# A change to a kernel

A Trainium2 kernel in raw Bass. Each change is traced through the code before it is run; then its result is given, and at the end why.

## The inputs

From the reference program:

~~~python
D_MODEL = 1024
BATCH = 1
SEQ = 256
DEPTH = 4
N_MIXERS = 3
N_MEM = 256
GRID_W = 64
HEAD_DIM = 64
ROPE_THETA = 10000.0
LN_EPS = 1e-5
RMS_EPS = 1e-6
MASK_VALUE = -1e30
FNET_GROUPS = 4
GQA_Q_HEADS = D_MODEL // HEAD_DIM
GQA_KV_HEADS = GQA_Q_HEADS // 4
Q_BLOCK = 128
DIL_PAIRS = ((128, 1), (512, 4), (2048, 16))
DIL_GROUPS = len(DIL_PAIRS)
DIL_HEADS = D_MODEL // HEAD_DIM
DIL_WIDTH = DIL_GROUPS * DIL_HEADS * HEAD_DIM
MEM_HEADS = 4
MEM_WIDTH = MEM_HEADS * HEAD_DIM
BRANCH_WIDTH = D_MODEL
INNER = BRANCH_WIDTH + MEM_WIDTH
TAIL = INNER + MEM_WIDTH
COLS_A = TAIL
COLS_B = GQA_Q_HEADS * HEAD_DIM + 2 * GQA_KV_HEADS * HEAD_DIM + TAIL
COLS_C = 3 * DIL_WIDTH + TAIL
N_LAYERS_A = (DEPTH + 2) // 3
N_LAYERS_B = (DEPTH + 1) // 3
N_LAYERS_C = DEPTH // 3
DEEPNORM_ALPHA = (2.0 * DEPTH) ** 0.25
DEEPNORM_BETA = (8.0 * DEPTH) ** -0.25
DEPTH_2 = 2
CHUNK = 128
D_MIX = D_MODEL
GMLP_HEADS = 4
GMLP_HEAD_DIM = 64
GMLP_W = GMLP_HEADS * GMLP_HEAD_DIM
SSD_HEADS = 6
def setup_inputs(seed=0):
    out = dict(first_inputs(seed))
    for name, value in second_inputs(seed + 1).items():
        if name != "x":
            out[name + "_2"] = value
    return out
def setup_inputs(seed=0):
    import zlib
    import numpy as np
    out = dict(_drawn_inputs(seed))
    spreads = {}
    factors = {'mem': 2.999,
     'w_mem_kv': 2.778,
     'q_norm_g': 8.0,
     'k_norm_g': 8.0,
     'gmlp_v_norm_g_2': 21.351,
     'gmlp_b_s_2': 8.0,
     'ssd_conv_b_2': 2.865,
     'ssd_norm_g_2': 4.023,
     'mla_q_norm_g_2': 8.0,
     'mla_kv_norm_g_2': 8.0,
     'final_norm_g_2': 22.465,
     'norm_mlp_g_2': 2.864}
    for name, (base, spread) in spreads.items():
        noise = np.random.default_rng([zlib.crc32(name.encode()), seed]).standard_normal(out[name].shape)
        drawn = base * np.exp(spread * noise) if base else spread * noise
        out[name] = __import__('jax').numpy.asarray(drawn.astype(out[name].dtype))
    for name, factor in factors.items():
        out[name] = (out[name] * factor).astype(out[name].dtype)
    return out
~~~

## The kernel

This version passes the check below. Parts that the changes do not touch are left out, as marked.

~~~python
from contextlib import ExitStack
import numpy as np
import concourse.bass as bass
from concourse import mybir
F32 = mybir.dt.float32
F32R = mybir.dt.float32r
I32 = mybir.dt.int32
ACT = mybir.ActivationFunctionType
ALU = mybir.AluOpType
AX = mybir.AxisListType
P = 128
S = 256
NB = S // P
D = 1024
KT = D // P
DH = 64
N_MEM = 256
MASKED = -1e30
BIG = 3.0e38
# ... lines 20 to 25 left out
PROBS = 4
HEADS_AHEAD = PROBS - 1
KV_HEADS = HEADS // 4
ALPHA = 8.0 ** 0.25
# ... lines 30 to 32 left out
SSD_H = 6
SSD_W = SSD_H * DH
XBC = SSD_W + 256
Q_RANK = 384
# ... lines 37 to 41 left out
C_UV, C_Z, C_XBC = 0, UV, UV + SSD_W
C_DT = C_XBC + XBC
C_CKV = C_DT + SSD_H + Q_RANK
DTQ = SSD_H + Q_RANK
KVR = KV_RANK + M_ROPE
HALF = GW // 2 + 1
RAW_SLOTS = 3
SPLIT_SLOTS = 3
# ... lines 50 to 101 left out
def build(nc, A, out):
    _, n_kept = constants()
    with ExitStack() as ctx:
# ... lines 105 to 109 left out
        h_hi = sb("h_hi", [P, KT, S], F32R)
        h_lo = sb("h_lo", [P, KT, S], F32R)
# ... lines 112 to 125 left out
        masked = sb("masked", [P, 2, 512])
        prob = sb("prob", [P, PROBS, 512])
        probT = sb("probT", [P, 2, 512])
        split_t = sb("split_t", [P, 2, 512])
# ... lines 130 to 132 left out
        bank = [ctx.enter_context(nc.psum_tensor(f"bank{i}", [P, 512], F32)) for i in range(8)]
# ... lines 134 to 136 left out
        ident = K("ident")
        class Steps:
            def __init__(self, name):
                self.sem = ctx.enter_context(nc.semaphore(name))
                self.order, self.made, self.unit = {}, 0, {}
                every.append(self)
            def at(self, key):
                return self.order.setdefault(key, len(self.order) + 1)
            def after(self, key):
                return self.sem, self.at(key)
            def next(self, key):
                self.made += 1
                assert self.at(key) == self.made, (key, self.at(key), self.made)
                self.unit[key] = len(units) - 1
                return 1
        every = []
        product_done = Steps("product_done")
        act_read = Steps("act_read")
        dve_read = Steps("dve_read")
        tiles_read = Steps("tiles_read")
        tiles_scaled = Steps("tiles_scaled")
# ... lines 158 to 162 left out
        tables_rounded = Steps("tables_rounded")
        tables_split = Steps("tables_split")
# ... lines 165 to 171 stand in the diff
        h_rounded = Steps("h_rounded")
        h_ready = Steps("h_ready")
# ... lines 174 to 220 left out
        left = {}
# ... lines 222 to 260 left out
        cqt = view(7936, NB, DTQ)
# ... lines 262 to 273 left out
        mkvT = gate[:, 4:10, :]
        conv = prob[:, :, :].rearrange("p a b -> p (a b)")[:, 0:1280].rearrange("p (t s) -> p t s", t=5)
# ... lines 276 to 281 stand in the diff
        a_neg = row[:, 652:664].rearrange("p (l h) -> p l h", l=2)
        d_skip = row[:, 664:676].rearrange("p (l h) -> p l h", l=2)
        def ln_cols(i):
            if i == 0:
                return col_a[:, 0:8], col_a[:, 8:16]
            return col_a[:, 16 + 8 * (i - 1):24 + 8 * (i - 1)], col_a[:, 48 + 8 * (i - 1):56 + 8 * (i - 1)]
        col_at, n_b = {}, 0
        for nm, n in (("mix", 8), ("mlp", 8), ("conv_w", 20), ("conv_b", 5), ("cq", 3), ("ckv", 2), ("ssd", 3), ("bs", 4)):
            col_at[nm] = (n_b, n)
            n_b += 2 * n
        assert n_b == N_COL_B
        def col(nm, l):
# ... lines 294 to 300 stand in the diff
        block = ctx.enter_context(nc.Block())
        def rows_of(w, k0, kts, c0, n):
            return w[k0:k0 + kts * P, c0:c0 + n].rearrange("(k p) n -> p k n", p=P), kts, n
        LAYERS = [("a", 0), ("b", 0), ("c", 0), ("a", 1)]
        LAYER_NAMES = [f"{k}{j}" for k, j in LAYERS] + [("d0", "mix")]
        BY_SCALAR = [(0, 0), (0, 1), (1, 1)]
# ... lines 307 to 317 left out
        C_BANK = {}
# ... lines 319 to 338 left out
        A_GATE_BANK, A_SPECTRUM_BANK = (2, 5, 1, 2, 7), (0, 4, 6, 7)
        B_PAIRS = [("m", p) for p in range(2)] + [("h", p) for p in range(8)]
        B_OUT_BANK, B_TURN_BANK = 7, (3, 6)
        B_CHUNK_BANK = ((2, 3), (0, 2), (0, 1))
# ... lines 343 to 349 left out
        def _(pe):
            def unit(source):
# ... lines 352 to 360 left out
            def hT(k, b=None):
# ... lines 362 to 378 left out
            def feature_major(key, b, source, act, reader=act_read, hidden=None, between=None):
# ... lines 380 to 384 left out
                _, kts, n = source
                tiles = n // P
                step = kts if hidden is None else 2
                for k0 in range(0, kts, step):
                    if hidden is not None:
                        pe.wait_ge(h_ready.sem, h_ready.at((hidden, k0 // 2)))
                    for m in range(tiles):
                        for k in range(k0, k0 + step):
                            i = mm3(o[:, m * S:(m + 1) * S], [a[:, k, m * P:(m + 1) * P] for a in w], act(k),
                                    k + m == 0, k == kts - 1 and m == tiles - 1)
                    if between is not None and k0 == 0:
# ... lines 396 to 402 stand in the diff
                    left[banks[b]] = reader.after(keys[b])
                o = [bank[banks[b]] for b in range(NB)]
                k0 = 0
                for s, source in enumerate(sources):
                    u, w = unit(source)
                    _, kts, n = source
                    step = kts if hidden is None else 2
                    for k2, b in [(k2, b) for k2 in range(0, kts, step) for b in range(NB)]:
                        last_unit = s == len(sources) - 1
                        for k in range(k2, k2 + step):
                            if hidden is not None and b == 0 and k % 2 == 0:
# ... lines 414 to 425 stand in the diff
                if b in left:
                    pe.wait_ge(*left[b])
                left[b] = reader.after(key)
# ... lines 429 to 432 left out
            def hidden_from_rows(L, b0):
                for b in range(NB):
                    for j in range(4):
                        if b == 0:
                            pe.wait_ge(rows_normal.sem, rows_normal.at((L, 0, j // 2)))
                            if b0 + j in left:
                                pe.wait_ge(*left[b0 + j])
                            left[b0 + j] = tiles_read.after((L, "zt", j))
                        elif j < 2:
                            pe.wait_ge(rows_normal_v.sem, rows_normal_v.at(L))
                        else:
                            pe.wait_ge(rows_normal.sem, rows_normal.at((L, 1, 1)))
                        for m in range(2):
                            k = 2 * j + m
                            i = nc.tensor.transpose(bank[b0 + j][:, m * S + b * P:m * S + (b + 1) * P], z[:, b, k * P:(k + 1) * P], ident)
                        if b == NB - 1:
                            i.then_inc(product_done.sem, product_done.next((L, "zt", j)))
            def turn_rows(L, b, js=range(4)):
# ... lines 451 to 457 stand in the diff
                        pe.wait_ge(*left[n_b])
                    left[n_b] = (tiles_scaled if b == 0 and j != 1 else tiles_read).after((L, "zt", b, j))
# ... lines 460 to 465 stand in the diff
                    if banks[b] in left:
                        pe.wait_ge(*left[banks[b]])
                    left[banks[b]] = reader.after(keys[b])
                    for kh in range(2):
# ... lines 470 to 472 left out
                        for k in range(4):
                            if k % 2 == 0:
                                pe.wait_ge(h_ready.sem, h_ready.at((L, b, 2 * kh + k // 2)))
                            m = mm3(bank[banks[b]][:, :], hT(4 * kh + k, b), (hi[:, k, :], lo[:, k, :]), kh + k == 0, kh == 1 and k == 3)
                        if kh == 1:
                            m.then_inc(product_done.sem, product_done.next(keys[b]))
                            unit_done[u] = keys[b]
                        elif b == 1:
                            m.then_inc(product_done.sem, product_done.next(("unit", u)))
# ... lines 482 to 484 left out
            def stream_tiles(L, added, n):
                for j in (2 * n, 2 * n + 1):
                    if 4 + j in left:
                        pe.wait_ge(*left[4 + j])
                    left[4 + j] = tiles_read.after((L, "zt", j))
                    for b in range(NB):
                        pe.wait_ge(dve_read.sem, dve_read.at((*added, n, b)))
                        for m in range(2):
                            k = 2 * j + m
                            i = nc.tensor.transpose(bank[4 + j][:, m * S + b * P:m * S + (b + 1) * P], x[:, b, k * P:(k + 1) * P], ident)
                    i.then_inc(product_done.sem, product_done.next((L, "zt", j)))
            def residual(L, n, bs=range(NB)):
# ... lines 497 to 510 stand in the diff
                for b in bs:
                    for k in range(kts):
# ... lines 513 to 520 stand in the diff
                        m.then_inc(product_done.sem, product_done.next(("unit", u)))
                unit_done[u] = (L, "wo", n, NB - 1) if k0 == 4 else ("unit", u)
            pe.wait_ge(ident_loaded, 16)
# ... lines 524 to 545 left out
            for li, (kind, j) in enumerate(LAYERS):
# ... lines 547 to 554 left out
                if kind == "a":
                    w = A["w_in_a"][j]
                    def spectrum():
# ... lines 558 to 560 left out
                        for g, b in [(g, b) for g in range(4) for b in range(NB)] if j == 0 else [(g, b) for b in range(NB) for g in range(4)]:
                            n_b = f1_bank(j, g, b)
# ... lines 563 to 637 left out
                    gate_product(2)
                    tokens(3)
# ... lines 640 to 645 stand in the diff
                    residual(L, 1)
                    out_unit(L, li, 1, 8, 2)
                    out_unit(L, li, 1, 0, 4)
                elif kind == "b":
                    w = A["w_in_b"][0]
                    def half_chunk(c, kh):
                        banks = B_CHUNK_BANK[c]
                        u, (hi, lo) = unit(rows_of(w, kh * 512, 4, c * 512, 512))
                        for b in range(NB):
                            if kh == 0:
                                if banks[b] in left:
                                    pe.wait_ge(*left[banks[b]])
# ... lines 658 to 663 left out
                                m.then_inc(product_done.sem, product_done.next(("unit", u)))
# ... lines 665 to 794 left out
                                m.then_inc(product_done.sem, product_done.next(("unit", u)))
# ... lines 796 to 810 left out
                                m.then_inc(product_done.sem, product_done.next(("unit", u)))
# ... lines 812 to 827 left out
                                    pe.wait_ge(act_read.sem, act_read.at((L, "xt", p // 2, g, t)))
# ... lines 829 to 947 left out
                if li < len(LAYERS) - 1:
                    for b in range(NB):
# ... lines 950 to 985 stand in the diff
                    u, ws = open_unit[L, nm, kh]
                    for b in bs:
# ... lines 988 to 991 left out
                        if kh == 1:
                            i.then_inc(product_done.sem, product_done.next((L, nm, b)))
                        elif b == NB - 1:
                            i.then_inc(product_done.sem, product_done.next(("unit", u)))
# ... lines 996 to 1005 left out
                        pe.wait_ge(row_scales.sem, row_scales.at(((L, "mix"), b)))
# ... lines 1007 to 1012 left out
                        pe.wait_ge(latent_normal.sem, latent_normal.at((L, "cq" if t < 2 else "ck", b)))
# ... lines 1014 to 1124 left out
                def turned(p):
                    for h in (2 * p, 2 * p + 1):
                        pe.wait_ge(probs_normal.sem, probs_normal.at((L, h)))
                        transposes((L, "t", h), MLA_TURN_BANK[h % 2], [prob[:, h % PROBS, k * P:(k + 1) * P] for k in range(3)], act_read)
# ... lines 1129 to 1143 left out
                def mix_out(n, kh, bs=range(NB)):
# ... lines 1145 to 1153 left out
                    for k, b in steps:
# ... lines 1155 to 1160 left out
                        if kh == 1 and k == 3:
                            i.then_inc(product_done.sem, product_done.next((L, "wo", n, b)))
                        elif k == 3 and b == NB - 1:
                            i.then_inc(product_done.sem, product_done.next(("unit", u)))
                    unit_done[u] = (L, "wo", n, NB - 1) if kh == 1 else ("unit", u)
# ... lines 1166 to 1172 stand in the diff
                turn_latents(0)
                turn_latents(1)
# ... lines 1175 to 1220 left out
                def up(e):
                    for u in range(2):
                        feature_major((L, "up", e, u), (2 * e + u) % 4,
                                      rows_of(A["mlp_w1_2"][l], 0, KT, (2 * e + u) * 256, 256), hT,
                                      hidden=(L, "mlp") if e + u == 0 else None,
                                      between=(lambda: stream_tiles((L, "mlp"), (L, "wo"), 1)) if e + u == 0 else None)
# ... lines 1227 to 1298 left out
        def _(act):
# ... lines 1300 to 1305 left out
            def round_weights(key, ahead=SPLIT_SLOTS):
                for u in range(w_rounded.made, min(N_UNITS, product_done.unit[key] + 1 + ahead)):
                    round_unit(u)
            def evac(key, dst, src, func=ACT.Copy, scale=1.0, bias=0.0, ahead=SPLIT_SLOTS):
                round_weights(key, ahead)
                act.wait_ge(product_done.sem, product_done.at(key))
                args = {} if func == ACT.Copy else {"bias": bias}
                nc.scalar.activation(dst, src, func, scale=scale, **args).then_inc(act_read.sem, act_read.next(key))
            def flat2(a):
                return a.rearrange("p a b -> p (a b)")
            def hidden_hi(L, nxt, tiles, tiles_there):
                for j in range(4):
                    act.wait_ge(tiles_there.sem, tiles_there.at((L, "zt", j)))
                    nc.scalar.activation(flat2(h_hi[:, 2 * j:2 * j + 2, :]), tiles[:, j % 2, :], ACT.Copy)\
                        .then_inc(h_rounded.sem, h_rounded.next((nxt, j)))
# ... lines 1321 to 1323 left out
                act.wait_ge(there.sem, there.made if there is tiles_scaled else there.at((L, "zt", b, j)))
                nc.scalar.activation(h_hi[:, 2 * j:2 * j + 2, b * P:(b + 1) * P], tile_slot(j), ACT.Copy).then_inc(h_rounded.sem, h_rounded.next((nxt, b, j)))
            def normal_rows(L, b, n):
                act.wait_ge(row_stats.sem, row_stats.at((L, b)))
                nc.scalar.activation(z[:, b, n * 512:(n + 1) * 512], bank[2 * n + b][:, :], ACT.Identity,
                                     scale=S_(8 + b, 1), bias=S_(10 + b, 1)).then_inc(rows_normal.sem, rows_normal.next((L, b, n)))
# ... lines 1330 to 1335 left out
                    act.wait_ge(product_done.sem, product_done.at((L, "zt", 0, j)))
# ... lines 1337 to 1340 left out
                    ins.then_inc(tiles_scaled.sem, tiles_scaled.next((L, "zt", 0, j)))
# ... lines 1342 to 1365 left out
            for li, (kind, j) in enumerate(LAYERS):
# ... lines 1367 to 1479 left out
                else:
# ... lines 1481 to 1566 left out
                    nc.scalar.activation(flat2(gate[:, 8:10, :]), flat2(gate[:, 8:10, :]), ACT.Silu).then_inc(gate_ready.sem, gate_ready.next((L, "early")))
# ... lines 1568 to 1572 left out
                    nc.scalar.activation(flat2(gate[:, 4:6, :]), bank[2][:, :], ACT.Silu).then_inc(gate_read.sem, gate_read.next((L, "gate", 2)))
# ... lines 1574 to 1578 left out
                        pair_scaled(q)
                        if q == C_TAIL + 1:
                            gate_raw(3, 2)
# ... lines 1582 to 1594 stand in the diff
                    act.wait_ge(square_sum.sem, square_sum.made)
                nc.scalar.activation(squares, a, ACT.Square, accum_out=total).then_inc(square_sum.sem, square_sum.next(key))
            def half_squares(L, key, b, n):
                cols = slice(n * 512, (n + 1) * 512)
                row_squares(z[:, b, cols], x[:, b, cols], S_(2 * b + n, 1), (L, key, b, n))
# ... lines 1600 to 1610 stand in the diff
                else:
                    round_weights(("d0", "dn", 1, 0), SPLIT_SLOTS - 1)
                    hidden_hi((L, "mix"), (L, "mix"), split_t, tiles_read)
# ... lines 1614 to 1618 left out
                def half_chunk_read(nm, b, dst, src, func, scale=1.0):
                    evac((L, nm, b), dst, src, func, scale=scale, ahead=2 + b)
# ... lines 1621 to 1623 left out
                def pair_exp(p):
                    for h in (2 * p, 2 * p + 1):
# ... lines 1626 to 1628 left out
                        for b, (c0, c1) in enumerate(((0, P), (P, P + S))):
# ... lines 1630 to 1633 left out
                            nc.scalar.activation(prob[:, h % PROBS, c0:c1], masked[:, h % 2, c0:c1], ACT.Exp, scale=-1.0,
                                                        bias=S_(16 + 4 * (h % PROBS) + b, 1), accum_out=S_(32 + 4 * (h % PROBS) + b, 1)).then_inc(exp_done.sem, exp_done.next((L, h, b)))
# ... lines 1636 to 1647 left out
                def latent_squares(nm, a, c0, n, s0):
                    for b in range(NB):
                        act.wait_ge(act_read.sem, act_read.at((L, nm, b)))
# ... lines 1651 to 1657 stand in the diff
                for b in range(NB):
                    half_chunk_read("ck", b, ckt[:, b, :], bank[CK_BANK[b]][:, 0:KVR], ACT.Identity, S_(8 + b, 1))
# ... lines 1660 to 1668 left out
                for n in range(2):
                    for b in range(NB):
# ... lines 1671 to 1674 left out
                        nc.scalar.activation(kvtok[:, b, n * 384:(n + 1) * 384].rearrange("p (h d) -> p h d", h=3)[:, :, DH:P], o[:, :, DH:P], ACT.Copy).then_inc(act_read.sem, act_read.next(key))
# ... lines 1676 to 1709 left out
                act.wait_ge(product_done.sem, product_done.at((L, "at")))
                nc.scalar.activation(flat2(r_hi[:, 0:2, :]), bank[GATING_BANK][:, :], ACT.Copy).then_inc(split_hi.sem, split_hi.next((L, "at")))
# ... lines 1712 to 1727 left out
                        act.wait_ge(dve_read.sem, dve_read.at((L, "wo", n, b)))
# ... lines 1729 to 1749 left out
        def _(dve):
            v = nc.vector
            def weights(key, ahead=SPLIT_SLOTS - 1):
                for u in range(w_split.made, min(N_UNITS, product_done.unit[key] + 1 + ahead)):
                    _, kts, n = units[u]
                    s, m = u % SPLIT_SLOTS, kts * n
                    dve.wait_ge(w_rounded.sem, w_rounded.at(u))
                    v.tensor_tensor(w_lo[:, s, 0:m], w_raw[:, u % RAW_SLOTS, 0:m], w_hi[:, s, 0:m].bitcast(F32), ALU.subtract)\
                        .then_inc(w_split.sem, w_split.next(u))
            def product(key, ahead=SPLIT_SLOTS - 1):
                weights(key, ahead)
                dve.wait_ge(product_done.sem, product_done.at(key))
            def link(ins):
                ins.then_inc(vector_step.sem, vector_step.next(vector_step.made))
                dve.wait_ge(vector_step.sem, vector_step.made)
# ... lines 1765 to 1770 left out
            MUL, ADD, SUB = ALU.mult, ALU.add, ALU.subtract
# ... lines 1772 to 1778 left out
            def flat2(a):
                return a.rearrange("p a b -> p (a b)")
# ... lines 1781 to 1819 stand in the diff
                return split_t[:, j // 2, j % 2 * 256:j % 2 * 256 + 256].rearrange("p (m s) -> p m s", m=2)
            def hidden_halves(L, nxt, gain, shift):
                def half_lo(b, j):
                    pair, cols = slice(2 * j, 2 * j + 2), slice(b * P, (b + 1) * P)
                    dve.wait_ge(h_rounded.sem, h_rounded.at((nxt, b, j)))
                    v.tensor_tensor(h_lo[:, pair, cols], tile_slot(j), h_hi[:, pair, cols].bitcast(F32), SUB).then_inc(h_ready.sem, h_ready.next((nxt, b, j)))
                def scaled(b, j):
# ... lines 1827 to 1830 left out
                    ins.then_inc(tiles_read.sem, tiles_read.next((L, "zt", b, j)))
                out_stats(L, 0, 0, SPLIT_SLOTS - 1)
# ... lines 1833 to 1839 stand in the diff
                half_lo(0, 1)
                out_stats(L, 1, 1, 1)
# ... lines 1842 to 1845 left out
                for j in range(5):
                    if j < 4:
                        dve.wait_ge(h_ready.sem, h_ready.at((nxt, 0, j)))
                        scaled(1, j)
                    if j:
                        dve.wait_ge(tiles_read.sem, tiles_read.at((L, "zt", 1, j - 1)))
                        half_lo(1, j - 1)
                dve.wait_ge(h_ready.sem, h_ready.made)
# ... lines 1854 to 1860 left out
            def row_norm(L, b, factor=1.0):
                mean, var = S_(152 + 2 * b, 1), S_(153 + 2 * b, 1)
                link(v.bn_aggr(S_(152 + 2 * b, 2), S_(128 + 12 * b, 12)))
                ts(S_(4 + b, 1), var, 2.0 ** 26, 1e-5 / factor ** 2 * 2.0 ** 26, MUL, ADD)
                link(rsqrt_col(S_(8 + b, 1), S_(4 + b, 1), S_(6 + b, 1)))
                v.scalar_tensor_tensor(S_(10 + b, 1), mean, -1.0, S_(8 + b, 1), MUL, MUL).then_inc(row_stats.sem, row_stats.next((L, b)))
            def out_stats(L, n, b, ahead):
                product((L, "wo", n, b), ahead)
                link(v.bn_stats(S_(128 + 12 * b + 6 * n, 6), bank[2 * n + b][:, :]))
            def normal_half(L, src):
                v.tensor_scalar(z[:, 1, 0:512], src, S_(154, 1), S_(9, 1), SUB, MUL).then_inc(rows_normal_v.sem, rows_normal_v.next(L))
            def gated(L, j, key, src, parts=range(3), ahead=SPLIT_SLOTS - 1):
                t, pair = split_t[:, 0, :], slice(2 * j, 2 * j + 2)
# ... lines 1874 to 1906 left out
            for li, (kind, j) in enumerate(LAYERS):
# ... lines 1908 to 2120 left out
                        if q == C_TAIL + 1:
                            heads_out(2, (L, "ao", 2))
                    heads_out(3, (L, "ao", 3))
# ... lines 2124 to 2137 stand in the diff
                ins = v.tensor_tensor(xx, xx, o[:, :], ADD) if factor is None else v.scalar_tensor_tensor(xx, o[:, :], factor, xx, MUL, ADD)
                ins.then_inc(dve_read.sem, dve_read.next(key))
            def rms(L, key, b):
# ... lines 2141 to 2146 left out
            for l in range(2):
# ... lines 2148 to 2150 left out
                def latent(i, nm, a, c0, n):
                    for b in range(NB):
                        dve.wait_ge(square_sum.sem, square_sum.at((L, nm, b)))
# ... lines 2154 to 2161 left out
                        dve.wait_ge(act_read.sem, act_read.at((L, "cq", b)))
# ... lines 2163 to 2315 left out
                        ins = v.scalar_tensor_tensor(uu, og[:, k, :, :], col("bs", l)[:, k:k + 1], uu, ADD, MUL)
# ... lines 2317 to 2358 left out
                    rms(L, "mix", b).then_inc(row_scales.sem, row_scales.next(((L, "mix"), b)))
# ... lines 2360 to 2415 left out
                def tile_scaled(j):
                    product(((L, "mlp"), "zt", j), SPLIT_SLOTS - 1 if j < 2 else 1)
                    if j >= 2:
                        dve.wait_ge(h_ready.sem, h_ready.at(((L, "mlp"), j - 2)))
                    for m in range(2):
                        k = 2 * j + m
                        ins = v.tensor_scalar(split_t[:, j % 2, m * S:(m + 1) * S], bank[4 + j][:, m * S:(m + 1) * S], col("mlp", l)[:, k:k + 1], None, MUL)
                    ins.then_inc(tiles_read.sem, tiles_read.next(((L, "mlp"), "zt", j)))
# ... lines 2424 to 2480 left out
~~~

## The check

Each version is built for the chip and then run in the instruction-level simulator with its race detector on. The run must end, and the outputs must be finite and agree with the reference within bounds. A version can fail by a data race, a semaphore race, a deadlock, NaN or inf, wrong values, a read of memory that it has not written, or a refusal by the build. The simulator fills memory that was never written with NaN and refuses most reads of bytes that still belong to an earlier tile. The race detector takes semaphore waits and drains, with what follows from them, as order. Queue order serves between TensorE's matmuls and transposes, except in the row-tile case below; on another engine it does not order a compute instruction's write after an earlier compute instruction's read, whatever the distance. It also counts as data races, when nothing orders them, two engines on one PSUM bank and 32-partition quadrant, reads included; two matmuls from different row tiles of one tiling mode into one bank and quadrant; and two Pool instructions in which different Q7 cores both read or both write the same 16 partitions, the cores being counted from each operand's start partition. A wait on an engine's compute instruction covers its earlier compute instructions. Most reads of SBUF or PSUM bytes last written under another tensor's name are refused, padding included.

## Change 1, to the kernel above

~~~diff
--- before.py
+++ after.py
@@ -165,7 +165,6 @@
         a_exp = Steps("a_exp")
         row_stats = Steps("row_stats")
         row_scales = Steps("row_scales")
-        tiles_gained = Steps("tiles_gained")
         xbc_scaled = Steps("xbc_scaled")
         rows_normal = Steps("rows_normal")
         rows_normal_v = Steps("rows_normal_v")
@@ -276,6 +275,8 @@
         gf = gate[:, 0:4, :].rearrange("p a b -> p (a b)")
         def S_(at, n):
             return stat[:, at:at + n]
+        def tile_place(j):
+            return (split_t if j < 2 else masked)[:, j % 2, :]
         q_gain, k_gain = row[:, 0:DH], row[:, DH:2 * DH]
         gv = row[:, 2 * DH:2 * DH + 512].rearrange("p (l n) -> p l n", l=2)
         dt_bias = row[:, 640:652].rearrange("p (l h) -> p l h", l=2)
@@ -294,7 +295,8 @@
             at, n = col_at[nm]
             return col_b[:, at + l * n:at + (l + 1) * n]
         ROW_A_DMAS, ROW_B_DMAS = 4, 8 + 6
-        CQ_BANK, CK_BANK, XBC_BANK, RMS_BANK, LATENT_BANK = (4, 5), (6, 7), (0, 1, 2), 3, (4, 5, 6)
+        CQ_BANKS = ((1, 2), (4, 5))
+        CK_BANK, XBC_BANK, RMS_BANK, LATENT_BANK = (6, 7), (0, 1, 2), 3, (4, 5, 6)
         CUM_BANK, QB_BANK, RC_BANK, KV_BANK, Z_BANK = 7, (3, 4, 5, 0), (1, 2, 6), (3, 4, 5, 0), (7, 3)
         XS_BANK, CB_BANK, WST_BANK, UV_BANK, ST_BANK, YD_BANK, YO_BANK = (4, 5), 0, 6, (1, 2), 4, (5, 0), 4
         QT_BANK, KT_BANK, GATING_BANK, MIXER_BANK, HEAD_BANK, MLA_TURN_BANK = (7, 6, 7), (3, 0, 3), 0, (1, 2), (3, 6), (6, 7)
@@ -396,7 +398,7 @@
                         between()
                 i.then_inc(product_done.sem, product_done.next(key))
                 unit_done[u] = key
-            def token_major(keys, banks, sources, act, reader=act_read, hidden=None, opened=True, closed=True):
+            def token_major(keys, banks, sources, act, reader=act_read, hidden=None, opened=True, closed=True, between=None):
                 for b in range(NB):
                     if opened and banks[b] in left:
                         pe.wait_ge(*left[banks[b]])
@@ -414,12 +416,13 @@
                                 pe.wait_ge(h_ready.sem, h_ready.at((hidden, (k0 + k) // 2)))
                             i = mm3(o[b][:, 0:n], act(k0 + k, b), [a[:, k, :] for a in w],
                                     opened and s == 0 and k == 0, closed and last_unit and k == kts - 1)
-                        if k2 + step < kts:
-                            continue
-                        if last_unit and closed:
-                            i.then_inc(product_done.sem, product_done.next(keys[b]))
-                        elif b == NB - 1:
-                            i.then_inc(product_done.sem, product_done.next(("unit", u)))
+                        if k2 + step == kts:
+                            if last_unit and closed:
+                                i.then_inc(product_done.sem, product_done.next(keys[b]))
+                            elif b == NB - 1:
+                                i.then_inc(product_done.sem, product_done.next(("unit", u)))
+                        if between is not None and b == NB - 1 and (k0 + k2) // 2 < 2:
+                            between((k0 + k2) // 2)
                     unit_done[u] = keys[NB - 1] if last_unit and closed else ("unit", u)
                     k0 += kts
             def transposes(key, b, ins, reader, width=P):
@@ -451,7 +454,7 @@
                 for j in js:
                     n_b = 4 + j
                     if b == 0 and j >= 2:
-                        pe.wait_ge(rows_normal_v.sem, rows_normal_v.at(L))
+                        pe.wait_ge(rows_normal_v.sem, rows_normal_v.at((L, 0)))
                     else:
                         pe.wait_ge(rows_normal.sem, rows_normal.at((L, b, j // 2)))
                     if n_b in left:
@@ -460,6 +463,28 @@
                     for k in (2 * j, 2 * j + 1):
                         i = nc.tensor.transpose(bank[n_b][:, k % 2 * P:(k % 2 + 1) * P], z[:, b, k * P:(k + 1) * P], ident)
                     i.then_inc(product_done.sem, product_done.next((L, "zt", b, j)))
+            def turn_last(L, b, js):
+                for j in js:
+                    if (b, j // 2) in ((0, 1), (1, 0)):
+                        pe.wait_ge(rows_normal_v.sem, rows_normal_v.at((L, b)))
+                    else:
+                        pe.wait_ge(rows_normal.sem, rows_normal.at((L, b, j // 2)))
+                    if b == 0:
+                        if 4 + j in left:
+                            pe.wait_ge(*left[4 + j])
+                        left[4 + j] = (tiles_scaled if j % 2 else tiles_read).after((L, "zt", j))
+                    for m in range(2):
+                        k = 2 * j + m
+                        i = nc.tensor.transpose(bank[4 + j][:, m * S + b * P:m * S + (b + 1) * P], z[:, b, k * P:(k + 1) * P], ident)
+                    if b == 1:
+                        i.then_inc(product_done.sem, product_done.next((L, "zt", j)))
+            def turn_x(L, j):
+                pe.wait_ge(*left[4 + j])
+                left[4 + j] = act_read.after(("x", j))
+                for b in range(NB):
+                    for m in range(2):
+                        i = nc.tensor.transpose(bank[4 + j][:, b * S + m * P:b * S + (m + 1) * P], tile_place(j)[:, m * S + b * P:m * S + (b + 1) * P], ident)
+                i.then_inc(product_done.sem, product_done.next(("x", j)))
             def chunk_by_halves(before, L, keys, banks, sources, reader):
                 opened = []
                 for b in range(NB):
@@ -497,14 +522,16 @@
                 for b in bs:
                     if 2 * n + b in left:
                         pe.wait_ge(*left[2 * n + b])
-                    if (n, b) == ((0, 1) if L == LAYER_NAMES[len(LAYERS) - 1] else (1, 0)):
-                        left[2 * n + b] = rows_normal_v.after(L)
+                    if (n, b) == (1, 0):
+                        left[2 * n + b] = rows_normal_v.after((L, 0))
+                    elif (n, b) == (0, 1) and L == LAYER_NAMES[len(LAYERS) - 1]:
+                        left[2 * n + b] = rows_normal_v.after((L, 1))
                     else:
                         left[2 * n + b] = rows_normal.after((L, b, n))
                     for j in range(4):
                         for part, h_part in enumerate(hT(4 * n + j, b)):
                             nc.tensor.matmul(bank[2 * n + b][:, j * P:(j + 1) * P], h_part, ident_r[:], start=j + part == 0, stop=False)
-            def out_unit(L, i, n, k0, kts, bs=range(NB), turned=False):
+            def out_unit(L, i, n, k0, kts, bs=range(NB), turned=None):
                 if bs[0] == 0:
                     open_unit[L, n, k0] = unit(rows_of(A["w_out"][i], k0 * P, kts, n * 512, 512))
                 u, w = open_unit[L, n, k0]
@@ -513,8 +540,8 @@
                         if n == 0 and b == 0 and k % 2 == 0:
                             pe.wait_ge(r_ready.sem, r_ready.at((L, (k0 + k) // 2)))
                         m = mm3(bank[2 * n + b][:, :], rT(k0 + k, b), [a[:, k, :] for a in w], False, k0 + k == 7)
-                        if turned and k == 1:
-                            turn_rows(L, 0, (0, 1))
+                        if turned is not None and k == 1:
+                            turned(L, 0, (0, 1))
                     if k0 == 4:
                         m.then_inc(product_done.sem, product_done.next((L, "wo", n, b)))
                     elif b == NB - 1:
@@ -640,6 +667,7 @@
                     gate_product(3)
                     for of in (4, 0, 1, 2, 3):
                         r_ready.at((L, of))
+                    rows_normal_v.at((L, 0))
                     residual(L, 0)
                     out_unit(L, li, 0, 8, 2)
                     out_unit(L, li, 0, 0, 4)
@@ -950,36 +978,25 @@
                         for j in range(4):
                             h_ready.at((LAYER_NAMES[li + 1], b, j))
                     for n, b in ((0, 0), (1, 0), (0, 1), (1, 1)):
-                        out_unit(L, li, n, 4, 4, (b,), (n, b) == (1, 1))
+                        out_unit(L, li, n, 4, 4, (b,), turn_rows if (n, b) == (1, 1) else None)
                     turn_rows(L, 0, (2, 3))
                 else:
-                    for n in range(2):
-                        out_unit(L, li, n, 4, 4)
-                    hidden_from_rows(L, 4)
+                    for n, b in ((0, 0), (1, 0), (0, 1), (1, 1)):
+                        out_unit(L, li, n, 4, 4, (b,), turn_last if (n, b) == (1, 1) else None)
+                    turn_last(L, 0, (2, 3))
+                    turn_last(L, 1, range(4))
             for j in range(4):
-                pe.wait_ge(tiles_read.sem, tiles_read.at((L, "zt", j)))
-                n = j // 2
-                for b in range(NB):
-                    n_b = 2 * b + n
-                    if j % 2 == 0:
-                        if n_b in left:
-                            pe.wait_ge(*left[n_b])
-                        left[n_b] = act_read.after(("x", b, n))
-                    for m in range(2):
-                        k = 2 * (j % 2) + m
-                        i = nc.tensor.transpose(bank[n_b][:, k * P:(k + 1) * P], split_t[:, j % 2, m * S + b * P:m * S + (b + 1) * P], ident)
-                    if j % 2 == 1:
-                        i.then_inc(product_done.sem, product_done.next(("x", b, n)))
-                    elif b == NB - 1:
-                        i.then_inc(product_done.sem, product_done.next(("xt", j)))
+                act_read.at(("x", j))
+            for j in range(2):
+                turn_x(LAYER_NAMES[len(LAYERS) - 1], j)
             for l in range(2):
                 L = f"d{l}"
                 w = A["w_in_2"][l]
                 if l == 1:
                     for n in range(2):
                         stream_tiles((L, "mix"), ("d0", "dn"), n)
-                def proj(nm, banks, c0, n, hidden=None):
-                    token_major([(L, nm, b) for b in range(NB)], banks, [rows_of(w, kh * 512, 4, c0, n) for kh in range(2)], hT, hidden=hidden)
+                def proj(nm, banks, c0, n, hidden=None, between=None):
+                    token_major([(L, nm, b) for b in range(NB)], banks, [rows_of(w, kh * 512, 4, c0, n) for kh in range(2)], hT, hidden=hidden, between=between)
                 def proj_half(nm, banks, c0, n, kh, bs=range(NB)):
                     if bs[0] == 0:
                         open_unit[L, nm, kh] = unit(rows_of(w, kh * 512, 4, c0, n))
@@ -1166,7 +1183,8 @@
                 for c in range(NB):
                     for g in range(2):
                         decay_ready.at((L, c, g))
-                proj("cq", CQ_BANK, C_DT, DTQ, hidden=(L, "mix"))
+                proj("cq", CQ_BANKS[l], C_DT, DTQ, hidden=(L, "mix"),
+                     between=(lambda pair: turn_x(LAYER_NAMES[len(LAYERS) - 1], 2 + pair)) if l == 0 else None)
                 proj("ck", CK_BANK, C_CKV, KVR)
                 channels(0, 256)
                 row_broadcast()
@@ -1582,13 +1600,33 @@
                     pair_turned(C_TAIL + 3)
                     act.wait_ge(gate_read.sem, gate_read.at((L, "gate", 3)))
                     nc.scalar.activation(flat2(gate[:, 6:8, :]), flat2(gate[:, 6:8, :]), ACT.Silu).then_inc(gate_ready.sem, gate_ready.next((L, "late")))
-                round_weights((L, "wo", 1, 0), 1 if li < len(LAYERS) - 1 else SPLIT_SLOTS - 1)
+                round_weights((L, "wo", 1, 0), 1)
                 if li < len(LAYERS) - 1:
                     hidden_halves_hi(L, LAYER_NAMES[li + 1], *ln_cols(li + 1))
                 else:
-                    for b, n in BY_SCALAR:
-                        normal_rows(L, b, n)
-                    hidden_hi(L, LAYER_NAMES[li + 1], masked, tiles_gained)
+                    normal_rows(L, 0, 0)
+                    round_weights((L, "wo", 1, 1), SPLIT_SLOTS - 1)
+                    normal_rows(L, 1, 1)
+                    gain, shift = ln_cols(li + 1)
+                    def tile_scaled(j):
+                        act.wait_ge(product_done.sem, product_done.at((L, "zt", j)))
+                        for m in range(2):
+                            k, half = 2 * j + m, slice(m * S, (m + 1) * S)
+                            ins = nc.scalar.activation(tile_place(j)[:, half].rearrange("p (c b a) -> p a b c", a=4, b=4), bank[4 + j][:, half].rearrange("p (a b c) -> p a b c", a=4, b=4),
+                                                       ACT.Identity, scale=gain[:, k:k + 1], bias=shift[:, k:k + 1])
+                        ins.then_inc(tiles_scaled.sem, tiles_scaled.next((L, "zt", j)))
+                    def tile_hi(j):
+                        there = tiles_scaled if j % 2 else tiles_read
+                        act.wait_ge(there.sem, there.at((L, "zt", j)))
+                        for m in range(2):
+                            ins = nc.scalar.activation(h_hi[:, 2 * j + m, :], tile_place(j)[:, m * S:(m + 1) * S], ACT.Copy, scale=col("mix", 0)[:, 2 * j + m:2 * j + m + 1])
+                        ins.then_inc(h_rounded.sem, h_rounded.next((LAYER_NAMES[li + 1], j)))
+                    tile_scaled(1)
+                    tile_hi(0)
+                    tile_hi(1)
+                    tile_scaled(3)
+                    tile_hi(2)
+                    tile_hi(3)
                 round_weights((L, "wo", 1, 1))
             def row_squares(squares, a, total, key):
                 if square_sum.made:
@@ -1600,11 +1638,12 @@
             for l in range(2):
                 L = f"d{l}"
                 if l == 0:
-                    for n in range(2):
-                        for b in range(NB):
-                            evac(("x", b, n), x[:, b, n * 512:(n + 1) * 512], bank[2 * b + n][:, :])
-                            act.wait_ge(act_read.sem, act_read.at(("x", b, n)))
-                            half_squares(L, "mix", b, n)
+                    for j in range(4):
+                        evac(("x", j), x[:, :, j * S:(j + 1) * S], bank[4 + j][:, :].rearrange("p (b n) -> p b n", b=NB), ahead=2)
+                        if j % 2:
+                            act.wait_ge(act_read.sem, act_read.at(("x", j)))
+                            for b in range(NB):
+                                half_squares(L, "mix", b, j // 2)
                     round_weights((L, "cq", 0), 2)
                     act.wait_ge(rows_b_loaded, 16 * ROW_B_DMAS)
                     nc.scalar.activation(row[:, 652:664], row[:, 652:664], ACT.Exp).then_inc(a_exp.sem, a_exp.next(0))
@@ -1651,7 +1690,7 @@
                         row_squares(split_t[:, 1, 0:n], a[:, b, c0:c0 + n], S_(44 + s0 + b, 1), (L, nm, b))
                 for b in range(NB):
                     act.wait_ge(row_scales.sem, row_scales.at(((L, "mix"), b)))
-                    half_chunk_read("cq", b, cqt[:, b, :], bank[CQ_BANK[b]][:, 0:DTQ], ACT.Identity, S_(8 + b, 1))
+                    half_chunk_read("cq", b, cqt[:, b, :], bank[CQ_BANKS[l][b]][:, 0:DTQ], ACT.Identity, S_(8 + b, 1))
                 latent_squares("cq", cqt, SSD_H, Q_RANK, 0)
                 act.wait_ge(steps_in.sem, steps_in.at((L, "e")))
                 nc.scalar.activation(S_(88, 12), S_(76, 12), ACT.Exp).then_inc(exp_small.sem, exp_small.next((L, "e")))
@@ -1781,39 +1820,25 @@
             def split(hi, lo, value):
                 link(v.tensor_copy(hi, value))
                 return v.tensor_tensor(lo, value, hi.bitcast(F32), SUB)
-            def split_hidden(L, nxt, b0, gain, shift, natural=False, js=range(4), next_gain=None):
-                tiles = split_t if next_gain is None else masked
+            def split_hidden(L, nxt, b0, gain, shift, js=range(4)):
                 for j in range(js[0], js[-1] + 2):
                     if j in js:
                         product((L, "zt", j))
                         if j >= 2:
                             dve.wait_ge(h_ready.sem, h_ready.at((nxt, j - 2)))
-                        if next_gain is not None and j >= 2:
-                            product(("xt", 0) if j == 2 else ("x", 1, 0))
-                        t = split_t[:, j % 2, :]
                         for m in range(2):
                             k = 2 * j + m
-                            src, dst = bank[b0 + j][:, m * S:(m + 1) * S], t[:, m * S:(m + 1) * S]
-                            if natural:
-                                src = src.rearrange("p (a b c) -> p a b c", a=4, b=4)
-                                dst = dst.rearrange("p (c b a) -> p a b c", a=4, b=4)
+                            src, dst = bank[b0 + j][:, m * S:(m + 1) * S], split_t[:, j % 2, m * S:(m + 1) * S]
                             if shift is None:
                                 ins = v.tensor_scalar(dst, src, gain[:, k:k + 1], None, MUL)
                             else:
                                 ins = v.tensor_scalar(dst, src, gain[:, k:k + 1], shift[:, k:k + 1], MUL, ADD)
                         ins.then_inc(tiles_read.sem, tiles_read.next((L, "zt", j)))
-                        if next_gain is not None:
-                            dve.wait_ge(tiles_read.sem, tiles_read.made)
-                            for m in range(2):
-                                half = slice(m * S, (m + 1) * S)
-                                ins = v.tensor_scalar(masked[:, j % 2, half], t[:, half], next_gain[:, 2 * j + m:2 * j + m + 1], None, MUL)
-                            ins.then_inc(tiles_gained.sem, tiles_gained.next((L, "zt", j)))
                     if j - 1 in js:
                         pair = slice(2 * j - 2, 2 * j)
-                        there = tiles_read if next_gain is None else tiles_gained
-                        dve.wait_ge(there.sem, there.at((L, "zt", j - 1)))
+                        dve.wait_ge(tiles_read.sem, tiles_read.at((L, "zt", j - 1)))
                         dve.wait_ge(h_rounded.sem, h_rounded.at((nxt, j - 1)))
-                        v.tensor_tensor(flat2(h_lo[:, pair, :]), tiles[:, (j - 1) % 2, :], flat2(h_hi[:, pair, :]).bitcast(F32), SUB)\
+                        v.tensor_tensor(flat2(h_lo[:, pair, :]), split_t[:, (j - 1) % 2, :], flat2(h_hi[:, pair, :]).bitcast(F32), SUB)\
                             .then_inc(h_ready.sem, h_ready.next((nxt, j - 1)))
                 dve.wait_ge(h_ready.sem, h_ready.made)
             def tile_slot(j):
@@ -1833,7 +1858,7 @@
                 out_stats(L, 1, 0, 1)
                 row_norm(L, 0, factor=ALPHA)
                 dve.wait_ge(row_stats.sem, row_stats.at((L, 0)))
-                v.tensor_scalar(z[:, 0, 512:], bank[2][:, :], S_(152, 1), S_(8, 1), SUB, MUL).then_inc(rows_normal_v.sem, rows_normal_v.next(L))
+                v.tensor_scalar(z[:, 0, 512:], bank[2][:, :], S_(152, 1), S_(8, 1), SUB, MUL).then_inc(rows_normal_v.sem, rows_normal_v.next((L, 0)))
                 out_stats(L, 0, 1, 1)
                 scaled(0, 1)
                 half_lo(0, 0)
@@ -2124,14 +2149,33 @@
                 if li < len(LAYERS) - 1:
                     hidden_halves(L, LAYER_NAMES[li + 1], *ln_cols(li + 1))
                 else:
-                    for n in range(2):
-                        for b in range(NB):
-                            out_stats(L, n, b, SPLIT_SLOTS - 1)
-                            if n == 1:
-                                row_norm(L, b, factor=ALPHA)
-                    normal_half(L, bank[1][:, :])
+                    out_stats(L, 0, 0, SPLIT_SLOTS - 1)
+                    out_stats(L, 1, 0, 1)
+                    row_norm(L, 0, factor=ALPHA)
+                    dve.wait_ge(row_stats.sem, row_stats.at((L, 0)))
+                    v.tensor_scalar(z[:, 0, 512:], bank[2][:, :], S_(152, 1), S_(8, 1), SUB, MUL).then_inc(rows_normal_v.sem, rows_normal_v.next((L, 0)))
+                    out_stats(L, 0, 1, 1)
+                    out_stats(L, 1, 1, 1)
+                    row_norm(L, 1, factor=ALPHA)
+                    dve.wait_ge(row_stats.sem, row_stats.at((L, 1)))
+                    v.tensor_scalar(z[:, 1, 0:512], bank[1][:, :], S_(154, 1), S_(9, 1), SUB, MUL).then_inc(rows_normal_v.sem, rows_normal_v.next((L, 1)))
                     dve.wait_ge(act_read.sem, act_read.at(("cols", "b")))
-                    split_hidden(L, LAYER_NAMES[li + 1], 4, *ln_cols(li + 1), natural=True, next_gain=col("mix", 0))
+                    gain, shift = ln_cols(li + 1)
+                    for j in (0, 2):
+                        product((L, "zt", j), 1)
+                        for m in range(2):
+                            k, half = 2 * j + m, slice(m * S, (m + 1) * S)
+                            ins = v.tensor_scalar(tile_place(j)[:, half].rearrange("p (c b a) -> p a b c", a=4, b=4), bank[4 + j][:, half].rearrange("p (a b c) -> p a b c", a=4, b=4),
+                                                  gain[:, k:k + 1], shift[:, k:k + 1], MUL, ADD)
+                        ins.then_inc(tiles_read.sem, tiles_read.next((L, "zt", j)))
+                    for j in range(4):
+                        dve.wait_ge(h_rounded.sem, h_rounded.at((LAYER_NAMES[li + 1], j)))
+                        for m in range(2):
+                            k = 2 * j + m
+                            ins = v.scalar_tensor_tensor(h_lo[:, k, :], tile_place(j)[:, m * S:(m + 1) * S], col("mix", 0)[:, k:k + 1], h_hi[:, k, :].bitcast(F32), MUL, SUB)
+                        ins.then_inc(h_ready.sem, h_ready.next((LAYER_NAMES[li + 1], j)))
+                        if j == 1:
+                            weights((L, "wo", 1, 1), SPLIT_SLOTS - 1)
             def add_rows(key, n, b, o, factor=None):
                 product(key)
                 xx = x[:, b, n * 512:(n + 1) * 512]
~~~

### Trace

1. Hunks, in order.
- `tiles_gained` goes. `tile_place(j)` is added: `split_t` for j 0 and 1, `masked` for j 2 and 3.
- `CQ_BANKS` gives layer d0 banks 1 and 2, and d1 banks 4 and 5.
- `token_major` gains `between`.
- `rows_normal_v` keys become `(L, b)`.
- `turn_last` transposes z into banks 4 to 7; `turn_x` turns finished tiles back into the same banks.
- `residual` renames its release keys; `out_unit` takes a function; the last layer's out units run in order (0,0), (1,0), (0,1), (1,1).
- `x` turns: 0 and 1 before d0, 2 and 3 inside cq.
- ACT: last-layer normal rows, `tile_scaled`, `tile_hi`, evacuation of x by j.
- DVE: `split_hidden` loses options; the last layer gets its own stats, tiles 0 and 2, and four `h_lo` pairs.

2. Builder order. `Steps.next` asserts that keys are made in the order first named. In a1, `residual(L, 0)` names `(L, 1)` for bank 1, and `residual(L, 1)` names `(L, 0)` for bank 2. Does that invert the DVE order, which makes `(L, 0)` first? The added `rows_normal_v.at((L, 0))` stands before both residuals, so the order is 0 then 1. For b and c only `(1, 0)` is special, so one key each. `rows_normal` in a1: `(L,0,0)`, then `(L,1,1)`; ACT makes the same two in that order.

3. More keys. `turn_last` names `tiles_read` zt0, zt2 and `tiles_scaled` zt1, zt3; DVE runs `for j in (0, 2)`, ACT runs 1 then 3. `act_read.at(("x", j))` for all four precedes cq's `reader.after(keys[b])`, matching ACT, which evacuates x0 to x3 before cq. `product_done` is made in PE order: x0, x1, x2, `("unit", u)`, x3. `h_rounded` is made 0 to 3, and `h_ready` likewise.

4. Out units. Call the last w_out unit U (n = 1), its partner U-1. `out_unit` opens U-1 at (0,0) and U at (1,0). The keys (1,0), (0,1) and (1,1) all record unit U. Can the three split slots hang?
- DVE `out_stats(L,0,0,2)` splits through U+1. ACT's `round_weights((L,"wo",1,0),1)` rounds U+1, whose slot held U-2, finished before (0,0).
- ACT next does `normal_rows(L,0,0)`, then rounds U+2, which needs U-1 finished: key (wo,0,1). PE reaches that before its `turned` wait inside (1,1).
- That wait is for `rows_normal` (L,0,0), already issued on ACT ahead of the U+2 round.

The remaining DVE waits use ahead 1, so U+1 only, until the `weights(...)` after j = 1. No cycle appears.

5. Row normals. DVE: stats of banks 0 and 2, `row_norm(L, 0)`, z[:,0,512:] from bank 2 with mean S_(152), scale S_(8). Then banks 1 and 3, `row_norm(L, 1)`, z[:,1,0:512] from bank 1 with S_(154), S_(9). ACT fills z[:,0,0:512] from bank 0 and z[:,1,512:] from bank 3. All four quarters have one writer. The (0,1) and (1,0) test in `turn_last` selects exactly the DVE quarters. Do ACT and DVE ever meet in one bank? DVE's `bn_stats` carries a `link` before `row_stats`, which `normal_rows` waits on, so banks 0 and 3 are ordered.

6. `turn_last`. With b = 0 it runs j 0,1 after k = 1 of (1,1), then 2,3; with b = 1 it runs 0 to 3 and increments zt j on the second block. It writes m*S + b*P, so for j = 1: columns 0, 256, then 128, 384. Bank 3's open sum is untouched, because the transposes go to banks 4 to 7. The PSUM page of the Trainium skill limits the clearing of accumulate bits to the bank written.

7. Tiles. DVE reads banks 4 and 6 after `product((L, "zt", j), 1)`; ACT reads 5 and 7 after its zt wait. Different banks, each after the second transpose. The permutation is the old one: source `(a b c)`, destination `(c b a)`, c = 16. Operands are one partition dim plus three free dims.

Does ACT overwrite split_t[:,1] or masked[:,1] while an older reader is running? Its zt wait follows the PE products, which follow `r_ready` and the row normals from both engines. The older accesses whose lines are left out lie before those in program order.

8. `tile_hi` on ACT reads `col("mix", 0)`, filled by an ACT evacuation under `act_read` ("cols","b"). Queue order is no order on ACT, and no such wait is printed there. But `tile_hi(0)` waits `tiles_read` zt0, and DVE incremented that after `dve.wait_ge(act_read.sem, act_read.at(("cols", "b")))`. Ordered by transitivity. `tile_scaled(1)` runs earlier, but uses col_a, which earlier layers' ACT work uses too. `tile_hi(1)` waits on `tiles_scaled` for ACT's own write.

9. Is `ACT.Copy` with a [P,1] scale legal? The ScalarE page gives every ACTIVATE a scale that may be a per-partition pointer, and the tables page says the table does not change that. No Copy in the printed before-code takes a pointer scale, so some builder risk remains.

The value: h_hi is the rounding of tile*gain; DVE's `scalar_tensor_tensor` MUL, SUB gives tile*gain - h_hi. DVE waits `h_rounded` j, which covers both tile writers, its own tiles through ACT's `tiles_read` wait.

10. `turn_x`. It waits `left[4 + j]`, which is the step that read the bank and wrote the tile, so it covers the SBUF input as well. Columns b*S + m*P receive feature block 2j+m of token block b; ACT reads the bank as `(b n)` into x[:, :, j*256:(j+1)*256]. Shapes are 2 by 256 on both sides. At odd j it waits x j, which covers j-1 on the same engine, and squares features 512*(j//2) on. The keys come (0,0), (1,0), (0,1), (1,1), as before. z is overwritten by squares only after the z transposes preceding x1 on PE.

11. `between`. In cq, s = 0: k2 = 0, b = 1 calls pair 0 (j 2); k2 = 2, b = 1 calls pair 1 (j 3). At s = 1 the value is 2 or 3, so no call. The unit increment stays on `i` before the call. cq's sums lie in banks 1 and 2, waited via `rows_normal_v`; the transposes use 6 and 7.

Slots: x2 records unit U+1, so ACT rounds U+3, whose slot held U, done. DVE's `weights` has split U+2, rounded early. The `round_weights((L, "cq", 0), 2)` needs U+1, incremented before turn_x 3. No hang here.

12. Reuse afterwards. ck takes banks 6 and 7 and waits x2 and x3 evacuations. split_t[:,1] is next written in the printed ACT code by `latent_squares`, after cq's product, hence after every turn_x. Channels on banks 1 or 2 must wait for cq's evacuation, which needs `row_scales` from squares alone. The body order of the channel code is left out.

13. Removed waits: `("xt", 0)` and `("x", 1, 0)` guarded two reused tiles; now four places exist, so nothing is overwritten. Other callers of `split_hidden` lie in omitted lines.

14. Weighing: no fault was met. The riskiest new access is ACT's read of `col("mix", 0)`, closed by DVE's wait on ("cols","b") ahead of `tiles_read` zt0. Residual doubt rests on Copy with a pointer scale and the unseen d0 lines. The version should pass.

Verdict before the run: it passes the check (chance of passing: 80 in 100).

### Result

The version passed the check. It also gave the right result on a Trainium2 chip.

## Why change 1 passed

A near version failed with a data race:

~~~text
PsumBankConflict: PSUM bank conflict (core 0): Activation READ(bank7) and the earlier PE WRITE(bank7) both use PSUM bank 7, partitions 0-31, and nothing orders them: the earlier instruction is PE instruction #3890 and engine Activation is only synchronized with PE instructions through #3886.
Prior Instruction I-4708 :  PE Matmult out=[dt.float32@bank7_set+384:[[512, 128], [1, 128]]] in=[dt.float32@const_set:[[4096, 128], [1, 128]], dt.float32@masked_set+896:[[1024, 128], [1, 128]]] start_tensor_calc=True stop_tensor_calc=True is_transpose=True tile_size=(128, 128) tile_position=(0, 0)  update:S[product_done]++1
[cut]
~~~

From that version to this one:

~~~diff
--- before.py
+++ after.py
@@ -417,12 +417,11 @@
                             i = mm3(o[b][:, 0:n], act(k0 + k, b), [a[:, k, :] for a in w],
                                     opened and s == 0 and k == 0, closed and last_unit and k == kts - 1)
+                        if k2 + step == kts:
+                            if last_unit and closed:
+                                i.then_inc(product_done.sem, product_done.next(keys[b]))
+                            elif b == NB - 1:
+                                i.then_inc(product_done.sem, product_done.next(("unit", u)))
                         if between is not None and b == NB - 1 and (k0 + k2) // 2 < 2:
                             between((k0 + k2) // 2)
-                        if k2 + step < kts:
-                            continue
-                        if last_unit and closed:
-                            i.then_inc(product_done.sem, product_done.next(keys[b]))
-                        elif b == NB - 1:
-                            i.then_inc(product_done.sem, product_done.next(("unit", u)))
                     unit_done[u] = keys[NB - 1] if last_unit and closed else ("unit", u)
                     k0 += kts
~~~

The version could most easily break where `between` puts `turn_x` inside `token_major`. `product_done` is one counter, and `next` gives out its values in code order. After the s = 0, k2 = 2, b = 1 matmuls, `if k2 + step == kts:` attaches the `("unit", u)` increment to `i` before `between((k0 + k2) // 2)` issues the transposes for `("x", 3)`. Key order therefore equals issue order on PE.

The near version called `between` first. `("x", 3)` took value N and the unit took N+1, although the unit's increment sat on the earlier matmul `i`. That matmul raised the count to N, so the wait in `evac(("x", j), ...)` passed with the transposes still to come.

The message fits. The named PE write, #3890, goes to `bank7` at +384 from `masked_set+896`, the last of `turn_x`'s four transposes for j = 3. Activation is ordered only through #3886, four PE instructions earlier, which is likely `i`. The assert in `next` passed because both keys were first named in that same wrong order.

The deciding rule comes from the code: a value must be given out in the order in which its increment fires. The PSUM page and the message supply the harm: two engines on one bank and quadrant, unordered.

The trace in hindsight. The forecast was right. Step 11 decided it: "The unit increment stays on `i` before the call" is the protecting line, and step 3 lists `("unit", u)` before x3. Neither step says that the opposite order would let the unit's matmul meet the x3 wait, and step 14 ranks the `col("mix", 0)` read as riskiest instead.

The recounted slots (U-2, U-1 and U freed for U+1, U+2 and U+3), banks and key orders agree with the code.

The pass settles step 9's doubt about `ACT.Copy` with a pointer scale: the build accepts it, and the chip result was right. Steps 7, 8, 12 and 13 rest partly on left-out lines: older tile readers, the filling of the columns, channel order and other callers.

To carry over. When a callback that increments a counting semaphore is placed inside a loop that increments the same one, check that each value is assigned in the order in which the carrying instructions are issued; an assert on key order does not see an increment attached late to an earlier instruction.
